# A change to a kernel

A Trainium2 kernel in raw Bass. Each change is traced through the code before it is run; then its result is given, and at the end why.

## The inputs

From the reference program:

~~~python
D_MODEL = 4096
BATCH = 1
SEQ = 256
DEPTH = 1
HGRN_HEADS = 16
HGRN_KEY_DIM = 128
HGRN_VAL_DIM = 128
HGRN_KEY_WIDTH = HGRN_HEADS * HGRN_KEY_DIM
HGRN_VAL_WIDTH = HGRN_HEADS * HGRN_VAL_DIM
CHUNK = 64
CONV_WIDTH = 2048
CONV_GROUPS = 16
CONV_K = 3
SPLIT_SIZES = (
    HGRN_KEY_WIDTH,
    HGRN_KEY_WIDTH,
    HGRN_VAL_WIDTH,
    HGRN_VAL_WIDTH,
    CONV_WIDTH,
    CONV_WIDTH,
    CONV_WIDTH,
    CONV_WIDTH,
    D_MODEL,
    D_MODEL,
)
IN_COLS = sum(SPLIT_SIZES)
EPS = 1e-6
kernel_name = "hgrn2_shortconv_gated_hybrid"
_drawn_inputs = setup_inputs
def setup_inputs(seed: int = 0) -> dict:
    key = jax.random.key(seed)
    ks = jax.random.split(key, 12)
    f32 = jnp.float32
    x = jax.random.normal(ks[0], (BATCH, SEQ, D_MODEL), f32)
    norm_w = 1.0 + 0.02 * jax.random.normal(ks[1], (DEPTH, D_MODEL), f32)
    w_in = jax.random.normal(ks[2], (DEPTH, D_MODEL, IN_COLS), f32) * D_MODEL ** -0.5
    lb_logits = 0.5 * jax.random.normal(ks[3], (DEPTH + 1, HGRN_KEY_WIDTH), f32)
    hgrn_norm_w = 1.0 + 0.02 * jax.random.normal(ks[4], (DEPTH, HGRN_VAL_DIM), f32)
    conv_w = jax.random.normal(ks[5], (DEPTH, CONV_K, CONV_WIDTH), f32) * CONV_K ** -0.5
    w_branch_a = jax.random.normal(ks[6], (DEPTH, HGRN_VAL_WIDTH, D_MODEL), f32) * HGRN_VAL_WIDTH ** -0.5
    w_branch_b = jax.random.normal(ks[7], (DEPTH, CONV_WIDTH, D_MODEL), f32) * CONV_WIDTH ** -0.5
    gate_bias = 0.01 * jax.random.normal(ks[8], (DEPTH, 2, D_MODEL), f32)
    w_out = jax.random.normal(ks[9], (DEPTH, D_MODEL, D_MODEL), f32) * D_MODEL ** -0.5
    final_norm_w = 1.0 + 0.02 * jax.random.normal(ks[10], (D_MODEL,), f32)
    return {"x": x, "norm_w": norm_w, "w_in": w_in, "lb_logits": lb_logits,
            "hgrn_norm_w": hgrn_norm_w, "conv_w": conv_w, "w_branch_a": w_branch_a,
            "w_branch_b": w_branch_b, "gate_bias": gate_bias, "w_out": w_out,
            "final_norm_w": final_norm_w}
def setup_inputs(seed=0):
    import zlib
    import numpy as np
    out = dict(_drawn_inputs(seed))
    spreads = {}
    factors = {'norm_w': 3.142, 'hgrn_norm_w': 64.0, 'gate_bias': 25.331, 'final_norm_w': 8.137}
    for name, (base, spread) in spreads.items():
        noise = np.random.default_rng([zlib.crc32(name.encode()), seed]).standard_normal(out[name].shape)
        drawn = base * np.exp(spread * noise) if base else spread * noise
        out[name] = __import__('jax').numpy.asarray(drawn.astype(out[name].dtype))
    for name, factor in factors.items():
        out[name] = (out[name] * factor).astype(out[name].dtype)
    return out
~~~

## The kernel

This version passes the check below. Parts that the changes do not touch are left out, as marked.

~~~python
import concourse.bass as bass
from concourse import mybir
from contextlib import ExitStack
F32 = mybir.dt.float32
F32R = mybir.dt.float32r
U32 = mybir.dt.uint32
ALU = mybir.AluOpType
ACT = mybir.ActivationFunctionType
AX = mybir.AxisListType
P = 128
T = 256
D = 4096
KT = D // P
BW = 2048
KB = BW // P
GW = 256
OW = 512
KC = 2
RING = 4
CD, CB = KT // KC, KB // KC
NP = BW // GW
NM = D // OW
XW = 512
XP = D // XW
XC = 1024
EARLY = (CD - RING) // 2
# ... lines 27 to 32 stand in the diff
X_WITH = {0: 0, 1: 1, 2: 2, 4: 3, 6: 4, 8: 5, 10: 6, 12: 7}
FQ_AT, FQ_FIRST = 22, 24
BRANCH = 2 * CD
MERGE = 2 * CD + 2 * CB
CONV_CHUNK = NP * BRANCH
MERGE_CHUNK = 2 * CONV_CHUNK
OUT_CHUNK = MERGE_CHUNK + NM * MERGE
CONV_GROUP = 2 * NP
# ... lines 41 to 73 left out
CONVS = NP - FIRST_SEVEN
# ... lines 75 to 88 left out
def build(nc, x, norm_w, w_in, lb_logits, hgrn_norm_w, conv_w, w_branch_a, w_branch_b,
          gate_bias, w_out, final_norm_w, out):
    ctx = ExitStack()
    with ctx:
        def sb(name, shape, dt=F32):
            return ctx.enter_context(nc.sbuf_tensor(name, shape, dt))
        def at(name, shape, offset, dt=F32):
            return nc.alloc_sbuf_tensor_at(name, shape, dt, offset=offset)
        def sem(name):
            return ctx.enter_context(nc.semaphore(name))
# ... lines 99 to 103 left out
        region_m = region_w + RING * KC * 2 * OW * 4
        region_g = region_m + M_BYTES
# ... lines 106 to 108 left out
        U = at("U", [P, KT, 2 * T], region_u, F32R)
        Y = at("Y", [P, 2 * KB, 2 * T], region_y, F32R)
        XS = at("XS", [P, 2, D], region_y)
        OX = at("OX", [P, O_SEVEN, 2 * P], region_y, F32R)
        region_h = region_y + O_SEVEN * 2 * P * 4
        YT = at("YT", [P, O_SEVEN, P], region_h)
        H = at("H", [P, 2, D], region_h)
        XR = [at(f"XR{i}", [P, 2, 2 * OW], region_h + 2 * D * 4 + i * 4 * OW * 4) for i in range(2)]
        FW = [at(f"FW{i}", [P, 2 * OW], region_h + 3 * D * 4 + i * 2 * OW * 4) for i in range(2)]
        QS = at("QS", [P, QRING, 2 * OW], region_w, F32R)
        QF = at("QF", [P, QRING, 2 * OW], region_w)
        RP = [at(f"RP{i}", [P, 4, OW], region_r + 2 * i * KC * OW * 4) for i in range(2)]
        WS = [QS[:, KC * i:KC * i + KC, :] for i in range(RING)]
        RAW = [RP[i // 2][:, i % 2 * KC:(i % 2 + 1) * KC, :] for i in range(RING)]
        region_v = region_m + (QRING - 2 * RING) * 2 * OW * 4
        XT = at("XT", [P, N_SEVEN, P], region_m + 8192)
        SV = at("SV", [P, 3, N_SEVEN, 2 * P], region_v, F32R)
        SF32 = at("SF32", [P, 3, N_SEVEN, 2 * P], region_v)
        MB = [at(f"MB{i}", [P, 2, OW], region_m + i * 2 * OW * 4) for i in range(3)]
        SQA = at("SQA", [P, XW], region_m)
        SQD = at("SQD", [P, XW], region_m + 4 * XW)
        VEC1 = at("VEC1", [P, P], region_m + 8 * XW)
        VEC2 = at("VEC2", [P, P], region_m + 8 * XW + 4 * P)
        VEC0 = at("VEC0", [KT, P], region_m + 8 * XW + 8 * P)
        W2 = 2 * T
        SF = at("SF", [P, W2], region_m + 12 * W2)
        region_a = region_y + KB * 2 * T * 4
        VG = at("VG", [P, 2, 2 * T], region_a)
        SG, PRE, K, SUF = [at(n, [P, W2], region_a + 4 * W2 * (i + 2))
                           for i, n in enumerate(("SG", "PRE", "K", "SUF"))]
        QX = at("QX", [P, 4, P], region_a + 24 * W2)
        scr = region_a + 24 * W2 + 16 * 192
        KL = at("KL", [P, 2, W2], scr)
        CS = at("CS", [P, 2, P], scr + 16 * T)
        AD = at("AD", [P, 4, P], scr + 24 * T)
        AO = at("AO", [P, 2, P], scr + 32 * T)
        O = at("O", [P, W2], scr + 36 * T)
        O2 = at("O2", [P, W2], scr + 44 * T)
        GA, GB = [at(n, [P, 2, OW], region_g + i * 2 * OW * 4) for i, n in enumerate(("GA", "GB"))]
        CF, CSF = GA[:, :, 0:T], GA[:, :, T:2 * T]
        CSG, CK = GB[:, :, 0:T], GB[:, :, T:2 * T]
        TX = at("TX", [P, 2, OW], region_y + (2 * KB - 2) * 2 * T * 4)
        SIG = TX[:, 0, :].rearrange("p (b c) -> p b c", b=2)
        UP = at("UP", [P, 2, T + 2], region_t)
        TMP = at("TMP", [P, OW], region_t)
# ... lines 154 to 159 stand in the diff
        VT1 = sb("VT1", [P, 32])
        VT2 = sb("VT2", [P, 49])
        LB = sb("LB", [P, 16])
        OMLB = sb("OMLB", [P, 16])
        LT = sb("LT", [P, 48])
        SSQ = sb("SSQ", [P, 2, NM])
        ST = sb("ST", [P, 24])
# ... lines 167 to 169 left out
        PS = [ctx.enter_context(nc.psum_tensor(f"PS{i}", [P, 2, OW], F32)) for i in range(2)]
        QL = ctx.enter_context(nc.psum_tensor("QL", [P, 4, 512], F32))
        SC = [QL[:, 0, :], QL[:, 1, :]]
        OB, SS = QL[:, 2, :], QL[:, 3, :]
# ... lines 174 to 180 stand in the diff
        w_used = sem("w_used")
        drained = sem("drained")
        x_loaded = [sem(f"x_loaded{i}") for i in range(XP)]
        x_first = sem("x_first")
# ... lines 185 to 188 left out
        consts = sem("consts")
# ... lines 190 to 193 left out
        lb_shift = sem("lb_shift")
        lb_exp = sem("lb_exp")
        lb_ready = sem("lb_ready")
        oml_copied = sem("oml_copied")
# ... lines 198 to 203 stand in the diff
        v_sums = sem("v_sums")
        v_hi = sem("v_hi")
        s1_hi = sem("s1_hi")
        v_ready = sem("v_ready")
# ... lines 208 to 228 left out
        level_ready = sem("level_ready")
        level_done = sem("level_done")
        level_read = sem("level_read")
# ... lines 232 to 260 left out
        def inv_rms(b):
            return ST[:, 12 + b:13 + b]
        def inv_square(b):
            return ST[:, b:b + 1]
        def level_mask(n):
            return MASK[:, n * P:(n + 1) * P]
# ... lines 267 to 284 left out
        def _(sp):
            sp.dma_start(VEC0[:, :], norm_w.rearrange("a (k p) -> (a k) p", p=P)).then_inc(gain_loaded, 16)
            def load_x(j, first=0, done=None):
                cols = slice(j * XW + first, (j * XW + KC * P) if done is not None else (j + 1) * XW)
                done = x_loaded[j] if done is None else done
# ... lines 290 to 292 left out
            def load_pair(blocks, i, c, chunk, free=True):
                s = c % RING
                src = w_in[0][rows(c), 0:8 * BW].rearrange("(k p) (g c) -> p k g c", p=P, c=BW)
                src = src[:, :, blocks, bass.ds((i + 1) * GW - GW, GW)]
# ... lines 297 to 301 left out
            def load_wide(w, col, c, chunk):
                s = c % RING
                sp.wait_ge(lo_ready, chunk - (RING - 1))
                src = w[rows(c), bass.ds(col, OW)]
# ... lines 306 to 310 left out
            def branch(i, kinds, chunk0, first=False):
                for n, blocks in enumerate(kinds):
                    for c in range(CD):
                        if first and n == 0:
                            if c == 0:
                                load_x(0, done=x_first)
                            elif c in X_WITH:
# ... lines 318 to 325 left out
            with sp.Fori(1, NP) as i:
# ... lines 327 to 329 left out
            def load_conv(i, k, c, chunk):
# ... lines 331 to 333 left out
                for g, blocks in enumerate((BLOCK_BG, BLOCK_CH)):
                    dst = RAW[s][:, g, :].rearrange("p (a c) -> p a c", a=2)
                    sp.dma_start(dst, src[:, blocks, i * GW:(i + 1) * GW]).then_inc(raw_loaded[s], 16)
            for n, plan in enumerate(CONV):
                i = FIRST_SEVEN + n
                for u, (kind, j) in enumerate(plan.units):
                    for h in range(2):
                        load_conv(i, j + KH * h, 2 * u + h, CONV_CHUNK + BRANCH * i + 2 * u + h)
            def load_gates(i, k, c, chunk):
# ... lines 343 to 345 left out
                sp.dma_start(RAW[s][:, :, :], src[:, :, bass.ds((i + 1) * OW - OW, OW)]).then_inc(raw_loaded[s], 16 * KC)
            def merge(i, first=False, last=False):
                chunk = MERGE_CHUNK + MERGE * i
                for u, (_, j) in enumerate(GATES.units):
                    for h in range(2):
                        load_gates(i, j + KH * h, 2 * u + h, chunk + 2 * u + h)
                    if u == 5 and not first:
                        sp.wait_ge(merged, i)
                        sp.dma_start(M_DRAM[bass.ds(i + 1 - 2, 1)].rearrange("o p b c -> p (o b) c"), GA[:, :, :]).then_inc(spilled, 16)
                    if u == 11:
                        if first:
                            sp.wait_ge(y_ready, 2 * NP)
                        else:
                            sp.wait_ge(spilled, 16 * i)
                        cols = bass.ds((i + 1) * OW - OW, OW)
                        for g in range(2):
                            sp.dma_start(BIAS[g][:, :], gate_bias[0, g, cols].partition_broadcast(P)).then_inc(bias_loaded, 16)
                for n, w in enumerate((w_branch_a, w_branch_b)):
# ... lines 364 to 383 left out
            for p, (kind, n, at_chunk, _) in enumerate(OUT_PARTS):
# ... lines 385 to 412 left out
        def _(pool):
            pool.memset(EPT[:, :], EPS).then_inc(consts, 1)
            pool.memset(IDN[:, :], 0.0).then_inc(consts, 1)
            pool.wait_ge(consts, 2)
            pool.affine_select(out=IDN[:, :], in_=IDN[:, :], compare_op=ALU.not_equal, fill=1.0, base=0,
                               pattern=[[-1, P]], channel_multiplier=1).then_inc(consts, 1)
            pool.memset(MASK[:, :], 1.0).then_inc(consts, 1)
            pool.memset(AD[:, :, :], 0.0).then_inc(consts, 1)
# ... lines 421 to 427 stand in the diff
                    pool.affine_select(out=v, in_=v, compare_op=ALU.is_ge, fill=0.0, base=-low,
                                       pattern=[[-2 * m, 64 // m], [0, m]], channel_multiplier=1).then_inc(consts, 1)
                    pool.wait_ge(consts, n_written + 1)
# ... lines 431 to 443 stand in the diff
            act.activation(ST[:, 19:20], EPT[:, :], ACT.Sqrt)
            def hi(chunk, s, free=True):
                act.wait_ge(raw_loaded[s], (chunk - s) * (16 * KC // RING) + 16 * KC)
# ... lines 447 to 475 left out
            def gates(i):
                for h in range(2):
                    one = bass.ds(i * 2 + h, 1)
# ... lines 479 to 481 left out
                act.activation(K[:, :], PRE[:, :], ACT.Copy, scale=-1.0, bias=1.0).then_inc(gate_f, 1)
# ... lines 483 to 488 left out
            def branch(i, chunk0, a=None, first=False, is_conv=False, last=False):
                for slot in range(SLOTS):
# ... lines 491 to 497 left out
                    if a is not None:
                        attention(a, slot)
                    if first and slot == EARLY:
                        act.wait_ge(x_var, 1)
                        act.activation(ST[:, 10:12], ST[:, 8:10], ACT.Sqrt, bias=EPT[:, :], scale=1.0 / D).then_inc(x_std, 1)
# ... lines 503 to 505 left out
                    if not is_conv and slot == 13:
                        act.wait_ge(fq_turned, i + 1)
                        act.activation(SF[:, :], SC[0][:, :], ACT.Sigmoid)
                        act.activation(DT[:, :, :], GA[:, :, T:2 * T], ACT.Sigmoid, scale=-1.0).then_inc(diag_gate, 1)
                    if not is_conv and slot == 14:
                        act.drain()
# ... lines 512 to 518 stand in the diff
                        act.wait_ge(drained, CONV_GROUP + 2 * i)
                        for b in range(2):
                            op = act.activation(CSF[:, b, :], PS[0][:, b, T:2 * T], ACT.Sigmoid, scale=inv_rms(b))
                        op.then_inc(gate_c, 1)
# ... lines 523 to 529 left out
            with act.Fori(1, NP) as i:
                branch(i, 0, a=i - 1)
            branch(0, CONV_CHUNK, a=NP - 1, is_conv=True, last=True)
# ... lines 533 to 535 left out
            def seven(plan, chunk0, used, sums, u, n_th, conv_of=None):
# ... lines 537 to 545 left out
                for m in range(2):
# ... lines 547 to 550 left out
                    if conv_of is not None and m == 0:
# ... lines 552 to 567 left out
            def product_hi(plan, chunk0, used, sums, conv_of=None):
                n_th = 0
                for u, (kind, _) in enumerate(plan.units):
# ... lines 571 to 590 left out
            for n, plan in enumerate(CONV):
# ... lines 592 to 595 left out
                act.wait_ge(y_ready, NP + i)
                act.activation(TX[:, 1, :], PS[0][:, 0, :], ACT.Copy).then_inc(a_out, 1)
                for c in range(RING):
                    if c == 3:
                        act.wait_ge(front_done, n + 1)
                        act.activation(GA[:, :, :], QL[:, 0:2, :], ACT.Copy).then_inc(front_out, 1)
# ... lines 602 to 608 left out
            def merge(i, first=False, last=False):
                chunk = MERGE_CHUNK + MERGE * i
                plan = FIRST_GATES if first else GATES
                product_hi(plan, chunk, used_at(i), sums_at(i), conv_of=NP - 1 if first else None)
# ... lines 613 to 615 left out
                for c in range(2 * CB + RING):
# ... lines 617 to 620 left out
                    if c == SIGMOID_AT:
                        act.wait_ge(gates_scaled, i + 1)
                        act.activation(GA[:, :, :], GA[:, :, :], ACT.Sigmoid).then_inc(merge_gate, 1)
# ... lines 624 to 711 left out
        def _(dve):
            def after():
                dve.drain()
# ... lines 715 to 727 left out
            def lo(chunk, s):
                dve.wait_ge(hi_ready, chunk + 1)
                dve.tensor_tensor(WS[s][:, :, OW:2 * OW], RAW[s][:, :, :], WS[s][:, :, 0:OW],
                                  ALU.subtract).then_inc(lo_ready, 1)
            for c in range(CD):
                for k in range(KC * c, KC * (c + 1)):
                    dve.wait_ge(u_hi, k + 1)
                    dve.scalar_tensor_tensor(U[:, k, T:2 * T], XB[k % len(XB)], NW[:, k:k + 1], U[:, k, 0:T],
                                             ALU.mult, ALU.subtract).then_inc(u_ready, 1)
                lo(c, c % RING)
                if c % 2 == 1:
# ... lines 739 to 743 left out
                    dve.tensor_tensor_reduce(out=SQD[:, :], in0=piece, in1=piece, scale=1.0, scalar=0.0,
                                             op0=ALU.mult, op1=ALU.add, accum_out=SSQ[:, 1, j:j + 1])
                    after()
            def x_rms():
                dve.wait_ge(x_sq, XP)
                dve.tensor_reduce(ST[:, 8:10], SSQ[:, :, 0:XP], AX.X, ALU.add).then_inc(x_var, 1)
                after()
                dve.tensor_scalar(ST[:, 14:16], ST[:, 8:10], 1.0 / D, EPS, ALU.mult, ALU.add)
                dve.wait_ge(x_std, 1)
                after()
                rstd(ST[:, 12:14], ST[:, 10:12], ST[:, 14:16], ST[:, 16:18])
                after()
                dve.tensor_tensor(ST[:, 0:2], ST[:, 12:14], ST[:, 12:14], ALU.mult)
                after()
            def seven_sums(step):
                def whole(dst, k, b):
                    cols, low = slice(b * P, (b + 1) * P), slice(T + b * P, T + (b + 1) * P)
                    dve.tensor_tensor(dst, U[:, k:k + N_SEVEN, cols], U[:, k:k + N_SEVEN, low], ALU.add)
# ... lines 762 to 769 left out
                if step == 2:
                    after()
                    dve.tensor_tensor(s1, s3, s1, ALU.subtract)
                    after()
                    dve.tensor_tensor(s3, s2, s3, ALU.subtract)
                if step == 3:
                    after()
                    dve.tensor_tensor(s2, s1, s2, ALU.subtract)
                    after()
                    dve.tensor_tensor(s4, s4, s2, ALU.add).then_inc(v_sums, 1)
            def seven_lo():
                dve.wait_ge(v_hi, 1)
                dve.tensor_tensor(SV[:, :, :, P:2 * P], SF32[:, :, :, P:2 * P], SV[:, :, :, 0:P], ALU.subtract)
            def first_sum_lo():
                dve.wait_ge(s1_hi, 1)
                dve.tensor_tensor(U[:, 0:N_SEVEN, T + P:2 * T], XT[:, :, :], U[:, 0:N_SEVEN, P:T], ALU.subtract).then_inc(v_ready, 1)
                after()
            def output_sums(half):
# ... lines 788 to 793 left out
                dve.tensor_tensor(s3, x11, x21, ALU.subtract)
                after()
                dve.tensor_tensor(s1, x21, x22, ALU.subtract)
                after()
                dve.tensor_tensor(s2, s1, x11, ALU.subtract)
                after()
                dve.tensor_tensor(s4, x12, s2, ALU.add).then_inc(v_sums, 1)
            def output_lo(half):
# ... lines 802 to 804 left out
                dve.tensor_tensor(SV[:, :, j, P:2 * P], SF32[:, :, j, P:2 * P], SV[:, :, j, 0:P], ALU.subtract)
                dve.tensor_tensor(OX[:, j, P:2 * P], YT[:, j, :], OX[:, j, 0:P], ALU.subtract).then_inc(v_ready, 1)
                after()
            def lower_bounds():
# ... lines 809 to 814 left out
                dve.tensor_tensor(LT[:, 0:16], VT1[:, 0:16], LT[:, 32:48], ALU.subtract)
                dve.tensor_tensor(LT[:, 16:32], VT1[:, 16:32], LT[:, 32:48], ALU.subtract).then_inc(lb_shift, 1)
                dve.wait_ge(consts, N_CONSTS)
                dve.wait_ge(lb_exp, 1)
                dve.tensor_tensor(LT[:, 32:48], LT[:, 0:16], LT[:, 16:32], ALU.add)
# ... lines 820 to 824 left out
                dve.tensor_scalar(OMLB[:, :], LB[:, :], -1.0, 1.0, ALU.mult, ALU.add).then_inc(lb_ready, 1)
            def halves(t, m):
                v = t.rearrange("p (n two m) -> p n two m", two=2, m=m)
                return v[:, :, 0, :], v[:, :, 1, :]
            def produce(n):
                m = LEVELS[n]
# ... lines 831 to 851 stand in the diff
                over_left = p_left[:, :, m - 1:m].broadcast_to([P, blocks, m])
                if m == 1:
                    dve.memset(s_right, 1.0)
                    dve.tensor_copy(s_left, over_right)
                else:
                    dve.tensor_tensor(s_left, s_left, over_right, ALU.mult)
                after()
                dve.tensor_tensor(p_right, p_right, over_left, ALU.mult)
                after()
            def consume(a, n):
                m = LEVELS[n]
                if m == P:
                    dve.tensor_copy(AO[:, :, :], SC[n % 2][:, 0:T].rearrange("p (h t) -> p h t", h=2)).then_inc(level_read, 1)
                    return
# ... lines 866 to 882 stand in the diff
                dve.copy_predicated(AD[:, 0:2, :], both, CS[:, :, :])
                dve.copy_predicated(AD[:, 2:4, :], both, SC[0][:, 0:T].rearrange("p (b t) -> p b t", b=2)).then_inc(scores_ready, 1)
# ... lines 885 to 899 stand in the diff
                if slot == 12:
                    dve.wait_ge(std_ready, a + 1)
                    dve.tensor_scalar(RS[:, 1, :], RS[:, 4, :], 1.0 / P, EPS, ALU.mult, ALU.add)
# ... lines 903 to 905 left out
                    dve.tensor_tensor(O[:, :].rearrange("p (g e) -> p g e", g=4),
                                      OB[:, :].rearrange("p (g e) -> p g e", g=4),
                                      RS[:, 2, :].unsqueeze(2).broadcast_to([P, 4, P]), ALU.mult)
# ... lines 909 to 912 left out
                if slot == 14:
                    dve.wait_ge(o_turned, a + 1)
                    ys = Y[:, bass.ds(a * 2, 2), :]
# ... lines 916 to 919 left out
                    dve.tensor_tensor(ys[:, :, T:2 * T], pair(O), ys[:, :, 0:T], ALU.subtract).then_inc(y_ready, 1)
            def convolve(a, step):
                if step == 1:
                    dve.wait_ge(conv_read, a + 1)
                    for j in range(1, 3):
                        for t in range(2):
                            tap = VT2[:, bass.ds(a * 2 + (16 * j + t), 1)]
                            acc = CK[:, t, :]
                            dve.scalar_tensor_tensor(acc, UP[:, t, j:T + j], tap, acc, ALU.mult, ALU.add)
                        after()
                if step == 2:
                    ys = Y[:, bass.ds(a * 2 + KB, 2), :]
# ... lines 932 to 935 left out
                    dve.tensor_tensor(ys[:, :, T:2 * T], CK[:, :, :], ys[:, :, 0:T], ALU.subtract).then_inc(y_ready, 1)
                    after()
            def scaled(dst, src):
                for b in range(2):
                    op = dve.tensor_scalar(dst[:, b, :], src[:, b, :], inv_rms(b), None, ALU.mult)
                return op
# ... lines 942 to 949 stand in the diff
                            lo(chunk0 + BRANCH * i + c + RING, c % RING)
                    if first and slot == EARLY:
                        x_rms()
                    if first and slot == 10:
                        lower_bounds()
                    if a is not None:
# ... lines 956 to 962 left out
                    if slot == 7:
# ... lines 964 to 975 left out
                        else:
                            scaled(GA, PS[0]).then_inc(drained, 1)
                        after()
                    if slot == 14 and not is_conv:
                        dve.wait_ge(fq_turned, i + 1)
# ... lines 981 to 988 stand in the diff
                        if is_conv:
                            dve.wait_ge(gate_c, 2 * i + 2)
                            for b in range(2):
# ... lines 992 to 998 left out
            with dve.Fori(1, NP) as i:
                branch(i, 0, a=i - 1)
            dve.memset(UP[:, :, 0:2], 0.0)
            branch(0, CONV_CHUNK, a=NP - 1, is_conv=True, last=True)
            def seven(plan, chunk0, used, sums_at, u, n_th):
# ... lines 1004 to 1011 left out
                for q, count, done in runs(plan.off + n + 3, 2):
                    op = dve.tensor_tensor(QF[:, q:q + count, OW:2 * OW], RP[s // 2][:, 1 + done:1 + done + count, :],
                                           w12.unsqueeze(1).broadcast_to([P, count, OW]), ALU.add)
                op.then_inc(t_sum, 1)
                def raw_lo(first, total):
                    dve.wait_ge(hi_ready, chunk + 1 + first)
                    for q, count, done in runs(plan.off + n + first, total):
                        rows = slice(1 + first + done, 1 + first + done + count)
                        op = dve.tensor_tensor(QS[:, q:q + count, OW:2 * OW], RP[s // 2][:, rows, :],
                                               QS[:, q:q + count, 0:OW], ALU.subtract)
# ... lines 1022 to 1026 left out
                dve.tensor_tensor(sums[2], sums[0], w22, ALU.add)
                after()
                dve.tensor_tensor(sums[3], sums[2], w21, ALU.add).then_inc(t_sum, 1)
                raw_lo(1, 2)
                for m in range(2):
                    dve.wait_ge(t_hi, sums_at + (2 * n_th + m + 1))
                    for q, count, _ in runs(plan.off + n + 3 + 2 * m, 2):
                        op = dve.tensor_tensor(QS[:, q:q + count, OW:2 * OW], QF[:, q:q + count, OW:2 * OW],
                                               QS[:, q:q + count, 0:OW], ALU.subtract)
                    op.then_inc(t_ready, 1)
            def plain(plan, chunk0, u, h):
# ... lines 1038 to 1040 left out
                for q, count, done in runs(plan.off + n, 2):
                    op = dve.tensor_tensor(QS[:, q:q + count, OW:2 * OW], RAW[s][:, done:done + count, :],
                                           QS[:, q:q + count, 0:OW], ALU.subtract)
                op.then_inc(lo_ready, 1)
            def next_lo(chunk, c, off):
                dve.wait_ge(hi_ready, chunk + 1)
                for q, count, done in runs(off + 2 * c, 2):
                    op = dve.tensor_tensor(QS[:, q:q + count, OW:2 * OW], RAW[c][:, done:done + count, :],
                                           QS[:, q:q + count, 0:OW], ALU.subtract)
                op.then_inc(lo_ready, 1)
            a, c, d, e = PS[0][:, 0, :], PS[0][:, 1, :], PS[1][:, 0, :], PS[1][:, 1, :]
            for n, plan in enumerate(CONV):
# ... lines 1053 to 1055 left out
                for u, (kind, _) in enumerate(plan.units):
# ... lines 1057 to 1067 left out
                dve.tensor_tensor(TX[:, 0, :], c, TX[:, 1, :], ALU.add)
                after()
                dve.tensor_tensor(TX[:, 1, :], d, TX[:, 0, :], ALU.add)
# ... lines 1071 to 1074 left out
                dve.tensor_tensor(GA[:, :, :], GA[:, :, :], TX[:, :, :], ALU.subtract)
                after()
                for b in range(2):
                    op = dve.tensor_tensor(GA[:, b, :], e, GA[:, b, :], ALU.add)
# ... lines 1079 to 1081 left out
                dve.tensor_tensor(GB[:, 0, :], a, GB[:, 0, :], ALU.add)
                dve.tensor_tensor(GB[:, 1, :], GB[:, 1, :], TX[:, 1, :], ALU.add).then_inc(drained, 1)
# ... lines 1084 to 1092 left out
            def gates_early(i):
# ... lines 1094 to 1101 left out
                dve.tensor_tensor(GA[:, 1, :], e, GB[:, 1, :], ALU.subtract).then_inc(drained, 1)
                after()
            def gates_late(i):
                dve.wait_ge(w_used, MERGE_CHUNK + MERGE * i + 2 * CD)
                dve.tensor_tensor(GA[:, :, :], QL[:, 0:2, :], GA[:, :, :], ALU.add)
                dve.tensor_tensor(GB[:, :, :], QL[:, 2:4, :], GB[:, :, :], ALU.add).then_inc(drained, 1)
# ... lines 1108 to 1119 left out
            def merge(i, first=False, last=False):
# ... lines 1121 to 1134 left out
                for c in range(2 * CB + RING):
# ... lines 1136 to 1149 left out
                    if c == CB - 1 + RING:
                        dve.wait_ge(w_used, chunk + 2 * CD + CB)
                        dve.wait_ge(merge_gate, 2 * i + 1)
                        dve.tensor_tensor(GA[:, :, :], PS[0][:, :, :], GA[:, :, :], ALU.mult).then_inc(drained, 1)
# ... lines 1154 to 1157 left out
                dve.tensor_tensor(GA[:, :, :], GA[:, :, :], GB[:, :, :], ALU.add).then_inc(merged, 1)
# ... lines 1159 to 1177 left out
            def output_early(p, n_s):
# ... lines 1179 to 1185 left out
                dve.tensor_tensor(GA[:, 1, :], e, GB[:, 1, :], ALU.subtract).then_inc(drained, 1)
                after()
            def output_late(chunk, n_s):
                dve.wait_ge(front_done, CONVS + NM + n_s + 1)
                dve.tensor_tensor(GA[:, :, :], QL[:, 0:2, :], GA[:, :, :], ALU.add).then_inc(half_drained, 1)
                dve.wait_ge(w_used, chunk + 2 * CD)
                dve.tensor_tensor(GB[:, :, :], QL[:, 2:4, :], GB[:, :, :], ALU.add).then_inc(drained, 1)
# ... lines 1193 to 1195 left out
            for p, (kind, n, at_chunk, _) in enumerate(OUT_PARTS):
                chunk = OUT_CHUNK + at_chunk
                if kind == "S":
# ... lines 1199 to 1224 left out
                    held = (p, n, (GA, GB))
                    n_s += 1
                    n_sq += 4
                else:
# ... lines 1229 to 1240 left out
                    dve.tensor_copy(GA[:, :, :], PS[0][:, :, :]).then_inc(drained, 1)
                    after()
                    held = (p, n, (GA,))
# ... lines 1244 to 1246 left out
            for b in range(2):
                h = GA[:, b, :]
                dve.wait_ge(half_summed, b + 1)
                dve.tensor_tensor(h, PS[1][:, b, :], XR[0][:, b, 0:OW], ALU.add)
                after()
                dve.tensor_tensor_reduce(out=GB[:, b, :], in0=h, in1=h, scale=1.0, scalar=0.0, op0=ALU.mult,
                                         op1=ALU.add, accum_out=SSQ[:, b, NM - 1:NM])
                after()
                dve.tensor_reduce(ST[:, 8 + b:9 + b], SSQ[:, b, :], AX.X, ALU.add).then_inc(tail_var, 1)
                after()
                dve.tensor_scalar(ST[:, 14 + b:15 + b], ST[:, 8 + b:9 + b], 1.0 / D, EPS, ALU.mult, ALU.add)
                dve.wait_ge(tail_std, b + 1)
                after()
                r, std, var, tmp = [ST[:, c + b:c + b + 1] for c in (12, 10, 14, 16)]
# ... lines 1261 to 1264 left out
                dve.tensor_scalar(tmp, tmp, -0.5, 1.5, ALU.mult, ALU.add)
# ... lines 1266 to 1268 left out
                for cols in (BY_DVE[0], BY_DVE[1], LAST, BY_DVE[2]):
                    if cols is LAST:
# ... lines 1271 to 1275 left out
        def _(pe):
            pe.wait_ge(consts, IDN_WRITTEN)
            pe.wait_ge(gain_loaded, 16)
            pe.transpose(PS[0][:, 0, 0:KT], VEC0[:, :], IDN[0:KT, 0:KT]).then_inc(gain_turned, 1)
            def turn_x(k):
                if k == 0:
                    pe.wait_ge(x_first, 16)
                elif k == KC or k % (XW // P) == 0:
# ... lines 1284 to 1286 left out
                for b in range(2):
                    op = pe.transpose(XB[k % len(XB)][:, b * P:(b + 1) * P], XS[:, b, k * P:(k + 1) * P], IDN[:, :])
# ... lines 1289 to 1291 left out
            def product(par, s, left, k0, n_tiles, halves=(0, 1)):
                w = WS[s]
                for k in range(KC):
                    at_k = k0 + k
                    for b in halves:
# ... lines 1297 to 1312 left out
                    op = pe.matmul(PS[0][:, b, :], U[:, k, b * P:(b + 1) * P], w[:, k, OW:2 * OW], start=False, stop=False)
                return op
            def turn(bank, blocks, done):
                for g, block in enumerate(blocks):
# ... lines 1317 to 1327 stand in the diff
                                           KL[:, n % 2, h * T + P:(h + 1) * T], start=True, stop=True)
                    else:
                        for b in range(2):
                            op = pe.matmul(SC[n % 2][:, b * P:(b + 1) * P], KL[:, n % 2, b * P:(b + 1) * P],
# ... lines 1332 to 1341 stand in the diff
                        o = [OB[:, h * T + b * P:h * T + (b + 1) * P] for b in range(2)]
                        pe.matmul(o[0], AD[:, 2 * h, :], v[0], start=True, stop=True)
                        pe.matmul(o[1], AO[:, h, :], v[0], start=True, stop=False)
                        op = pe.matmul(o[1], AD[:, 2 * h + 1, :], v[1], start=False, stop=True)
# ... lines 1346 to 1349 left out
            def turn_fq(i, first):
                pe.wait_ge(drained, 2 * i + 1)
                if first:
                    pe.wait_ge(lb_ready, 1)
                    pe.transpose(SS[0:KB, 0:P], OMLB[:, :], IDN[:, :])
                blocks = [GA[:, b, h * P:(h + 1) * P] for h in range(4) for b in range(2)]
                for g in range(4):
                    pe.transpose(SC[1][:, g * P:(g + 1) * P], blocks[g], IDN[:, :])
                turn(SC[0], blocks[4:], fq_turned)
            def turn_conv(a, factor, u):
                pe.wait_ge(drained, CONV_GROUP + 2 * a + 2)
                blocks = [(h, b) for h in range(2) for b in range(2)]
                for g, (h, b) in enumerate(blocks):
                    pe.transpose(factor[:, g * P:(g + 1) * P], CF[:, b, h * P:(h + 1) * P], IDN[:, :])
                turn(u, [CSG[:, b, h * P:(h + 1) * P] for h, b in blocks], conv_turned)
            def turn_merged(i, rows, banks):
                blocks = [rows[:, b, t * P:(t + 1) * P] for t in range(4) for b in range(2)]
                for g in range(4):
                    pe.transpose(banks[0][:, g * P:(g + 1) * P], blocks[g], IDN[:, :])
                turn(banks[1], blocks[4:], m_turned)
            def turn_vectors():
                pe.wait_ge(vec_loaded, 48)
                pe.transpose(SC[1][:, 0:32], VEC1[0:32, :], IDN[0:32, 0:32])
                pe.transpose(SC[1][:, 32:81], VEC2[0:49, :], IDN[0:49, 0:49]).then_inc(vec_turned, 1)
# ... lines 1374 to 1389 left out
            def branch(i, chunk0, group0, a=None, first=False, is_conv=False):
                def between(c):
                    if a is not None:
# ... lines 1393 to 1401 left out
            with pe.Fori(1, NP) as i:
                branch(i, 0, 0, a=i - 1)
            branch(0, CONV_CHUNK, CONV_GROUP, a=NP - 1, is_conv=True)
# ... lines 1405 to 1413 left out
            def plain(plan, chunk0, u, j, front=None, back=None, between=None):
# ... lines 1415 to 1417 left out
                for m in range(4):
# ... lines 1419 to 1421 left out
                    if m == 0 and front is not None:
                        pe.wait_ge(*front)
                    if m == 2 and back is not None:
                        pe.wait_ge(*back)
                    if m == 2 and between is not None:
# ... lines 1427 to 1432 left out
                    elif final and m == 3:
                        op.then_inc(w_used, 2 * CD)
                    elif final and m == 2:
                        op.then_inc(block_used, 3)
                    elif first and m == 2:
                        op.then_inc(block_used, 3)
                    elif not by_columns or m == 3:
# ... lines 1440 to 1480 left out
            def merge(i, first=False, last=False):
# ... lines 1482 to 1496 left out
                pe.wait_ge(y_ready, 2 * NP)
# ... lines 1498 to 1564 left out
~~~

## The check

Each version is built for the chip and then run in the instruction-level simulator with its race detector on. The run must end, and the outputs must be finite and agree with the reference within bounds. A version can fail by a data race, a semaphore race, a deadlock, NaN or inf, wrong values, a read of memory that it has not written, or a refusal by the build. The simulator fills memory that was never written with NaN and refuses most reads of bytes that still belong to an earlier tile. The race detector takes semaphore waits and drains, with what follows from them, as order. Queue order serves between TensorE's matmuls and transposes, except in the row-tile case below; on another engine it does not order a compute instruction's write after an earlier compute instruction's read, whatever the distance. It also counts as data races, when nothing orders them, two engines on one PSUM bank and 32-partition quadrant, reads included; two matmuls from different row tiles of one tiling mode into one bank and quadrant; and two Pool instructions in which different Q7 cores both read or both write the same 16 partitions, the cores being counted from each operand's start partition. A wait on an engine's compute instruction covers its earlier compute instructions. Most reads of SBUF or PSUM bytes last written under another tensor's name are refused, padding included.

## Change 1, to the kernel above

~~~diff
--- before.py
+++ after.py
@@ -27,6 +27,9 @@
 SLOTS = CD
 PERIOD = 256
 LEVELS = (1, 2, 4, 8, 16, 32, 64, 128)
+L0 = 2
+NL = len(LEVELS) - L0
+BANDS = 2 ** L0
 EPS = 1e-6
 BLOCK_QF, BLOCK_VG, BLOCK_CH, BLOCK_BG = slice(0, 2), slice(2, 4), slice(5, 7), slice(4, 8, 3)
 G_A, G_B = 8 * BW, 8 * BW + D
@@ -154,6 +157,8 @@
         MASK = at("MASK", [P, 8 * P], region_a + 28 * 1024)
         OML = at("OML", [P, BW], region_y + (KB - 4) * 2 * T * 4)
         DT = at("DT", [P, 2, T], scr + 44 * T)
+        QD = at("QD", [P, 2, T], region_m)
+        QV = at("QV", [P, 2, T], region_m + 2 * T * 4)
         BIAS = [sb("BIAS", [P, OW]), TMP]
         IDN = sb("IDN", [P, P])
         NW = sb("NW", [P, KT])
@@ -174,7 +179,7 @@
         L_DRAM = nc.dram_tensor("one_less_bound", (KB, P), F32, kind="Internal").ap()
         M_DRAM = nc.dram_tensor("merged_rows", (NM, P, 2, OW), F32, kind="Internal").ap()
         XB = [b[:, 0:T] for b in (PS[1][:, 0, :], PS[1][:, 1, :], SC[0], SC[1], OB, SS)]
-        EPS_WRITTEN, IDN_WRITTEN, N_CONSTS = 1, 3, 35
+        EPS_WRITTEN, IDN_WRITTEN, N_CONSTS = 1, 3, 6 + 4 * (NL - 1) + 1
         raw_loaded = [sem(f"raw_loaded{i}") for i in range(RING)]
         hi_ready = sem("hi_ready")
         lo_ready = sem("lo_ready")
@@ -198,6 +203,8 @@
         oml_stored = sem("oml_stored")
         oml_loaded = sem("oml_loaded")
         diag_gate = sem("diag_gate")
+        band_ready = sem("band_ready")
+        band_moved = sem("band_moved")
         x_turned = sem("x_turned")
         u_hi = sem("u_hi")
         u_ready = sem("u_ready")
@@ -421,7 +428,7 @@
             pool.memset(CS[:, :, :], 0.0).then_inc(consts, 1)
             pool.wait_ge(consts, 6)
             n_written = 6
-            for n, m in enumerate(LEVELS[:7]):
+            for n, m in enumerate(LEVELS[L0:7], L0):
                 for two in range(2):
                     v = level_mask(n).rearrange("p (j two r) -> p j two r", two=2, r=m)[:, :, two, :]
                     low = 0 if two else m
@@ -431,13 +438,16 @@
                     pool.affine_select(out=v, in_=v, compare_op=ALU.is_ge, fill=0.0, base=low + m - 1,
                                        pattern=[[2 * m, 64 // m], [0, m]], channel_multiplier=-1).then_inc(consts, 1)
                     n_written += 2
-            v = level_mask(7)
+            v = level_mask(7).rearrange("p (j r) -> p j r", r=BANDS)
             pool.affine_select(out=v, in_=v, compare_op=ALU.is_ge, fill=0.0, base=-1,
-                               pattern=[[1, P]], channel_multiplier=-1).then_inc(consts, 1)
+                               pattern=[[BANDS, P // BANDS], [0, BANDS]], channel_multiplier=-1).then_inc(consts, 1)
             pool.wait_ge(oml_copied, 1)
             pool.dma_start(L_DRAM, VEC0[0:KB, :]).then_inc(oml_stored, 16)
             pool.wait_ge(oml_stored, 16)
             pool.dma_start(OML[:, :], L_DRAM.rearrange("h p -> (h p)").partition_broadcast(P)).then_inc(oml_loaded, 16)
+            for n in range(NP * (BANDS - 1)):
+                pool.wait_ge(band_ready, n + 1)
+                pool.dma_start(QV[0:P - 1, :, :], QD[1:P, :, :]).then_inc(band_moved, 16)
         @block.scalar
         def _(act):
             act.wait_ge(consts, EPS_WRITTEN)
@@ -512,7 +522,7 @@
                         if a is None:
                             act.wait_ge(lb_ready, 1)
                         else:
-                            act.wait_ge(level_ready, 8 * a + 8)
+                            act.wait_ge(level_ready, NL * a + NL)
                         gates(i)
                     if is_conv and slot == 7:
                         act.wait_ge(w_used, chunk0 + BRANCH * i + CD)
@@ -831,21 +841,18 @@
                 blocks = W2 // (2 * m)
                 p_left, p_right = halves(PRE[:, :], m)
                 s_left, s_right = halves(SUF[:, :], m)
-                if m < P:
+                if L0 <= n and m < P:
                     q_right = QX[:, :, :].rearrange("p g (n two m) -> p g n two m", two=2, m=m)[:, :, :, 1, :]
-                if m < P:
                     for h in range(2):
                         side = KL[:, n % 2, (1 - h) * T:(2 - h) * T].rearrange("p (b n two m) -> p b n two m", b=2, two=2, m=m)[:, :, :, 1, :]
-                        op = dve.tensor_tensor(side, q_right[:, 2 * h:2 * h + 2],
-                                               p_right.rearrange("p (g n) m -> p g n m", g=4)[:, 2 * h:2 * h + 2], ALU.mult)
-                else:
+                        dve.tensor_tensor(side, q_right[:, 2 * h:2 * h + 2],
+                                          p_right.rearrange("p (g n) m -> p g n m", g=4)[:, 2 * h:2 * h + 2], ALU.mult)
+                elif m == P:
                     q_right = QX[:, :, :].rearrange("p (h two) x -> p h two x", two=2)[:, :, 1, :]
-                    op = dve.tensor_tensor(halves(KL[:, n % 2, :], m)[1], q_right, p_right, ALU.mult)
-                if m == 1:
-                    op = dve.tensor_copy(halves(KL[:, n % 2, :], m)[0], halves(K[:, :], m)[0])
-                else:
-                    op = dve.tensor_tensor(halves(KL[:, n % 2, :], m)[0], halves(K[:, :], m)[0], s_left, ALU.mult)
-                op.then_inc(level_ready, 1)
+                    dve.tensor_tensor(halves(KL[:, n % 2, :], m)[1], q_right, p_right, ALU.mult)
+                if n >= L0:
+                    dve.tensor_tensor(halves(KL[:, n % 2, :], m)[0], halves(K[:, :], m)[0], s_left,
+                                      ALU.mult).then_inc(level_ready, 1)
                 if m == T // 2:
                     return
                 over_right = p_right[:, :, m - 1:m].broadcast_to([P, blocks, m])
@@ -866,17 +873,25 @@
                 after()
                 both = level_mask(n).bitcast(U32).unsqueeze(1).broadcast_to([P, 2, P])
                 dve.copy_predicated(CS[:, :, :], both, SC[n % 2][:, 0:T].rearrange("p (b t) -> p b t", b=2)).then_inc(level_read, 1)
-            def diagonal(a):
-                dve.wait_ge(oml_loaded, 16)
-                row = OML[:, bass.ds(a * T, T)].unsqueeze(1).broadcast_to([P, 2, T])
-                dve.tensor_tensor(DT[:, :, :], DT[:, :, :], row, ALU.mult)
+            def band(a, j):
+                if j == 0:
+                    dve.wait_ge(oml_loaded, 16)
+                    row = OML[:, bass.ds(a * T, T)].unsqueeze(1).broadcast_to([P, 2, T])
+                    dve.tensor_tensor(DT[:, :, :], DT[:, :, :], row, ALU.mult)
+                    after()
+                else:
+                    dve.wait_ge(band_moved, 16 * ((BANDS - 1) * a + j))
+                q = GA[:, :, 0:T] if j == 0 else QV[:, :, :]
+                dve.tensor_tensor(QD[:, :, :], q, DT[:, :, :], ALU.mult)
                 after()
                 dve.tensor_reduce(ST[:, 20:24].rearrange("p (h b) -> p b h", b=2),
-                                  DT[:, :, :].rearrange("p b (h e) -> p b h e", h=2), AX.X, ALU.add)
-                after()
-            def diagonal_in():
-                eye = IDN[:, :].bitcast(U32).unsqueeze(1).broadcast_to([P, 4, P])
-                dve.copy_predicated(AD[:, :, :], eye, ST[:, 20:24].unsqueeze(2).broadcast_to([P, 4, P]))
+                                  QD[:, :, :].rearrange("p b (h e) -> p b h e", h=2), AX.X, ALU.add)
+                after()
+                if j < BANDS - 1:
+                    dve.tensor_tensor(QD[:, :, :], q, QD[:, :, :], ALU.subtract).then_inc(band_ready, 1)
+                eye = IDN[:, 0:P - j].bitcast(U32).unsqueeze(1).broadcast_to([P, 4, P - j])
+                dve.copy_predicated(AD[:, :, j:P], eye, ST[:, 20:24].unsqueeze(2).broadcast_to([P, 4, P - j]))
+                after()
             def scores(a):
                 both = level_mask(7).bitcast(U32).unsqueeze(1).broadcast_to([P, 2, P])
                 after()
@@ -885,15 +900,14 @@
             def attention(a, slot):
                 if slot == 0:
                     dve.wait_ge(gate_f, a + 1)
-                if slot == 1:
-                    diagonal(a)
-                    diagonal_in()
-                if 2 <= slot < 10:
+                if L0 + 2 <= slot < 10:
                     consume(a, slot - 2)
                 if slot == 9:
                     scores(a)
                 if slot < 8:
                     produce(slot)
+                if slot < BANDS:
+                    band(a, slot)
                 if slot == 10:
                     dve.wait_ge(gate_g, a + 1)
                     dve.tensor_tensor(pair(SG), pair(SG), VG[:, :, T:2 * T], ALU.mult)
@@ -942,8 +956,8 @@
             def branch(i, chunk0, a=None, first=False, is_conv=False, last=False):
                 for slot in range(SLOTS):
                     for c in (2 * slot, 2 * slot + 1):
-                        if a is not None and c == 2 * slot + 1 and 2 <= slot < 10:
-                            dve.wait_ge(level_done, 8 * a + slot - 1)
+                        if a is not None and c == 2 * slot + 1 and L0 + 2 <= slot < 10:
+                            dve.wait_ge(level_done, NL * a + (slot - L0 - 1))
                         if a is not None and c == 19:
                             dve.wait_ge(scores_turned, a + 1)
                         if not (first and slot < EARLY):
@@ -981,8 +995,8 @@
                         dve.tensor_copy(QX[:, :, :], SC[1][:, :].rearrange("p (g x) -> p g x", g=4))
                         if first:
                             dve.tensor_copy(VEC0[0:KB, :], SS[0:KB, 0:P]).then_inc(oml_copied, 1)
+                            dve.memset(QV[:, :, :], 0.0)
                         dve.wait_ge(diag_gate, i + 1)
-                        dve.tensor_tensor(DT[:, :, :], DT[:, :, :], GA[:, :, 0:T], ALU.mult)
                     if slot == 15:
                         after()
                         dve.wait_ge(w_used, chunk0 + BRANCH * i + 2 * CD)
@@ -1317,11 +1331,11 @@
                     op = pe.transpose(bank[:, g * P:(g + 1) * P], block, IDN[:, :])
                 op.then_inc(done, 1)
             def attention(a, c):
-                if (c % 2 == 0 and 4 <= c < 18) or c == 19:
+                if (c % 2 == 0 and 4 + 2 * L0 <= c < 18) or c == 19:
                     n = 7 if c == 19 else (c - 4) // 2
-                    pe.wait_ge(level_ready, 8 * a + (n + 1))
-                    if n >= 2:
-                        pe.wait_ge(level_read, 8 * a + (n - 1))
+                    pe.wait_ge(level_ready, NL * a + (n - L0 + 1))
+                    if n >= L0 + 2:
+                        pe.wait_ge(level_read, NL * a + (n - L0 - 1))
                     if n == 7:
                         for h in range(2):
                             op = pe.matmul(SC[n % 2][:, h * P:(h + 1) * P], KL[:, n % 2, h * T:h * T + P],
@@ -1332,10 +1346,10 @@
                                            KL[:, n % 2, T + b * P:T + (b + 1) * P], start=True, stop=True)
                     op.then_inc(level_done, 1)
                 if c == 19:
-                    pe.wait_ge(level_read, 8 * a + 7)
+                    pe.wait_ge(level_read, NL * a + (NL - 1))
                     turn(SC[0], [CS[:, b, :] for b in range(2)], scores_turned)
                 if c == 22:
-                    pe.wait_ge(level_read, 8 * a + 8)
+                    pe.wait_ge(level_read, NL * a + NL)
                     pe.wait_ge(scores_ready, a + 1)
                     for h in range(2):
                         v = [VG[:, b, h * P:(h + 1) * P] for b in range(2)]
~~~

### Trace

1. The hunks in order.
 - Constants: `L0 = 2`, `NL = 6`, `BANDS = 4`.
 - Buffers: `QD` at `region_m` and `QV` at `region_m + 2048`, 2048 bytes per partition each.
 - `N_CONSTS` becomes a formula, and semaphores `band_ready` and `band_moved` are added.
 - Pool: masks for levels 2..6, a new level 7 mask, and 24 DMAs `QV[0:P-1] <- QD[1:P]`.
 - ACT: `level_ready` target `NL * a + NL`.
 - DVE `produce`: no `KL` for n < 2.
 - DVE: `band(a, j)` replaces `diagonal` and `diagonal_in`, in slots 0..3; `consume` runs in slots 4..9.
 - DVE: `level_done` targets are renumbered. Slot 14 gains the `QV` memset and loses the `DT * GA` product.
 - PE: level matmuls start at c = 8, with renumbered waits.

2. Constants. Pool makes 6 increments, then 4 for each of levels 2..6 (20), then 1 for level 7. The total is 27, and the formula gives 6 + 4·5 + 1 = 27. `n_written` goes from 6 to 26 on the way. The counts agree.

3. Does the new level 7 mask select the right pairs? The pattern `[[4, 32], [0, 4]]`, base -1, multiplier -1 keeps 1 where 4·j - 1 - p >= 0, so where source p lies in an earlier group of four than the column. Pairs inside a group must then come from the bands. The distances inside a group are 0..3, which is exactly j = 0..3. Bands also write pairs that cross a group edge, but `scores` in slot 9 overwrites those from `CS`, with the same mathematical value. Coverage is complete.

4. Does the recurrence give the right score? `DT` becomes sigmoid(-f)·OML = k. At j = 0, `QD = q*k` and its sum over e is q·k. Then `QD = q - q*k = q*(1-k)`, the decayed query, and 1-k is the forget factor since `K = 1 - PRE`. The DMA sets QV[s] = QD[s+1], so V1[s] = q[s+1]·f[s+1]. One more step gives V2[s] = q[s+2]·f[s+2]·f[s+1]. The reduce over QV·k gives the score of t = s + j against s. `IDN[:, 0:P-j]` over `AD[:, :, j:P]` selects column s + j of row s. `ST` is indexed 2h + b, as the PE reads `AD`. The last rows of a 128-token block are not selected, and cross-block pairs use `AO`. Values hold.

5. Who writes QV partition 127? The DMA covers 0..126 only. `dve.memset(QV[:, :, :], 0.0)` in slot 14 of the first branch covers all rows, and the DMA follows a DVE `band_ready` increment that comes later in DVE order. Row 127 stays 0 for every a. No NaN arises.

6. Do the region_m neighbours collide? QD covers bytes 0..2047 (`SQA`) and QV 2048..4095 (`SQD`). VEC1 starts at 4096, VEC2 at 4608, VEC0 at 5120, SF at 6144 and XT at 8192. `SQD` is DVE's own and each use is followed by `after()`. `SQA`'s producer is left out, but `x_rms` waits `x_sq` up to XP before slot 14. Later tenants (`MB`, any `QS` rows reaching here) belong to phases after the conv branch. There PE's c = 22 waits `scores_ready`, which follows band 3, which followed the last `band_moved` wait. The space is free in its window.

7. Handshake for a = 0. Band 0 increments `band_ready` to 1 on the subtract, the last reader of q and the writer of QD. Pool then issues DMA 0. Band 1 waits `band_moved >= 16`, before it writes QD or reads QV. Band 2 waits 32 and band 3 waits 48; band 3 adds no increment. For a = 1 the targets are 64, 80, 96. For a = 7, j = 3 the target is 16·24 = 384, and Pool issues 24 DMAs. Could one DMA's increments satisfy another's wait? The next DMA needs a `band_ready` that DVE gives only after waiting for the whole previous one, so only one is in flight. The Trainium skill's DMA page says the full increment means the data landed. Every target is a full multiple of 16 and is reached by completed DMAs only.

8. WAR on QV: DMA j overwrites it after band j's subtract, which is the second read. After band 3 the next DMA waits for the next a's band 0. WAR on QD: the multiply of band j+1 follows the DMA wait. Inside a band, `after()` stands between multiply and reduce, between reduce and subtract, and after the copy. `ST[:, 20:24]` is rewritten only after that last drain.

9. Is q still in `GA` at slot 0 of the next branch? `scaled(GA, PS[0])` writes it in slot 7 of branch a. The next printed DVE write of GA is slot 7 of the following branch. In conv, ACT's `CSF` write waits `drained >= 16`, met at the end of branch 7, so it is not held behind band 0. But it writes GA columns T..2T, while band reads 0..T, so the bytes are disjoint. The omitted part of DVE slot 15 is not visible; no printed line puts GA there.

10. `DT` shares bytes with `O2` and is now live through slot 3. ACT rewrites DT in slot 13 after `fq_turned`, which follows DVE's slot 7 `drained`. The O2 writer is left out; attention output exists only after c = 22, which waits `scores_ready`, behind band 3. DVE's retained `diag_gate` wait covers the RAW on DT.

11. Is `AD` still being read when slot 0 writes it, one slot earlier than before? DVE's slot 12 waits `std_ready`, whose statistic needs the PE products that read AD. That wait is in the preceding branch. OML for a = 7 is columns 1792..2047, Y row 15, and is read in slot 0; y of a = 7 is written in slot 14. This closes.

12. Level counts. `level_ready` gains 6 per a. PE at c = 8 (n = 2) waits 6a+1; c = 12 (n = 4) waits 6a+3 and `level_read` 6a+1, the read of level 2 from SC[0]; c = 19 (n = 7) waits 6a+6 and `level_read` 6a+4, level 5 from SC[1]. The turn then waits 6a+5, and c = 22 waits 6a+6. DVE slot 4 waits `level_done` 6a+1, slot 9 waits 6a+6. KL[0] is rewritten by produce(4) after that slot 4 wait. First use of SC[0] at c = 8 follows DVE's QX copy and its `diag_gate` wait, hence ACT's SF read. ACT's gates wait 6a+6, the final read of K, PRE and SUF.

13. Drains around removed blocks. `produce(0)` ends with a `p_right` write and its own `after()`, and band 0's `after()` also comes before produce(1) reads it. Bands 1 and 2 do the same for produce(2) and produce(3). Slot 4 has band 3 and the drain in `consume` before produce(4). With n < 2, SUF is still initialised at m = 1 and multiplied at m = 2. For n >= 2 the KL read of `s_left` and the in-place multiply behind it keep their text and adjacency; the diff brings no new instance.

14. Deadlock: band 0 needs `oml_loaded`, whose source is copied in slot 14 of the first branch. Pool reaches its loop only after that, and DVE does not need band DMAs earlier. No cycle. The operands are fp32 SBUF on DVE, and the DMA is SBUF to SBUF from Pool with dim 0 carrying the partitions.

15. Weighing: no fault follows from printed lines. The riskiest access is the DMA write of `QV` beside DVE's reads. It closes through `.then_inc(band_ready, 1)` on the last q read and `dve.wait_ge(band_moved, 16 * ((BANDS - 1) * a + j))`. The longer lives of GA and DT rest partly on unseen lines. The forecast is a pass.

Verdict before the run: it passes the check (chance of passing: 86 in 100).

### Result

The version passed the check. It also gave the right result on a Trainium2 chip.

## Why change 1 passed

A near version read memory that it had not written, or went out of bounds:

~~~text
RuntimeError: Attempt to read data for sbuf tensor XT_63 (id: 21) accessed memory that's potentially conflicting with
  - QD_95 (line 99, 
~~~

From that version to this one:

~~~diff
--- before.py
+++ after.py
@@ -158,6 +158,6 @@
         OML = at("OML", [P, BW], region_y + (KB - 4) * 2 * T * 4)
         DT = at("DT", [P, 2, T], scr + 44 * T)
-        QD = at("QD", [P, 2, T], region_m + 8192)
-        QV = at("QV", [P, 2, T], region_m + 8192 + 2 * T * 4)
+        QD = at("QD", [P, 2, T], region_m)
+        QV = at("QV", [P, 2, T], region_m + 2 * T * 4)
         BIAS = [sb("BIAS", [P, OW]), TMP]
         IDN = sb("IDN", [P, P])
~~~

The easiest place to break was the placement of the two new buffers in a region with many tenants. `QD` at `region_m` covers bytes 0 to 2047, and `QV` at `region_m + 2 * T * 4` covers 2048 to 4095. Both end below `VEC1` at 4096, `VEC0` at 5120, `SF` at 6144 and `XT` at 8192. They share bytes with `SQA` and `SQD`, scratch for the sums of squares of x, and with `MB[0]` and row 8 of `QS` and `QF`, tenants that step 6 places in a later phase.

The near version put `QD` at `region_m + 8192`, the very start of `XT`. Its message refuses a read of `XT` whose bytes conflict with `QD`. That read is likely the one in `first_sum_lo` or another read while the seven-product operands are prepared; the message names no instruction. The deciding rule, from the check and the message, is that the simulator refuses most reads of bytes last written under another tensor's name.

The shared buffers are also kept in order. `.then_inc(band_ready, 1)` sits on the subtract, the last read of q. `dve.wait_ge(band_moved, 16 * ((BANDS - 1) * a + j))` admits the next band only after the full DMA increment, up to 16·24 = 384. The Trainium skill's DMA page says that only the full count means that the data landed. The run on the chip agrees.

The trace in hindsight. Step 6 decided it by laying out the offsets, and step 7 closed the DMA handshake. One remark in step 9 is false: it says that ACT's `CSF` write is not held behind band 0. The line before its `drained` wait is `act.wait_ge(w_used, chunk0 + BRANCH * i + CD)`, which asks for the first 16 chunks of the conv branch. DVE makes the low part of chunk 15 only at c = 11, in slot 5, after bands 0 to 3. So the write is ordered after the bands, and the step's conclusion stands, with the disjoint columns as a second reason.

Step 6 is thin where the near version failed: it lists "XT at 8192" but never says when `XT` is live against the bands, only that the byte ranges are apart. Steps 6, 9, 10 and 11 rest partly on left-out lines: the writers of `SQA`, slot 15 on DVE, the writer of `O2`, and the statistic behind `std_ready`. The pass settles these doubts for the simulator, and the correct result on the chip shows no harm there in that run.

To carry over. When a change places new buffers by hand in a shared SBUF region, write down the byte range of every tenant, and for each one that overlaps check that its earlier reads and writes are ordered before the new write, that its later writes are ordered after the last use of the new buffers, and that no later read expects its old data.
